# A change to a kernel

A Trainium2 kernel in raw Bass. Each change is traced through the code before it is run; then its result is given, and at the end why.

## The inputs

From the reference program:

~~~python
D_MODEL = 1024
BATCH = 1
SEQ = 1024
DEPTH = 1
CHUNK = 64
Q_BLOCK = 128
SGU_CHUNK = 128
HEAD_DIM = 64
D_ATTN = D_MODEL // 2
N_ATTN_HEADS = D_ATTN // HEAD_DIM
D_SGU = D_MODEL // 2
SGU_GROUP_DIM = 64
N_SGU_GROUPS = D_SGU // SGU_GROUP_DIM
D_MIX = D_ATTN + D_SGU
D_IN = 3 * D_ATTN + N_ATTN_HEADS + 2 * D_SGU
D_FF = -(-8 * D_MODEL // (3 * 256)) * 256
EPS = 1e-6
CTX_LEN = 256
GRID_W = 64
N_HEADS = 16
N_KV_HEADS = 4
GROUP = N_HEADS // N_KV_HEADS
HEAD_DIM_2 = D_MODEL // N_HEADS
ATTN_WIDTH = N_HEADS * HEAD_DIM_2
KV_WIDTH = N_KV_HEADS * HEAD_DIM_2
WINDOW = 128
ROPE_BASE = 10000.0
CONV_WIDTH = D_MODEL
CONV_SIZE = 3
N_EXPERTS = 16
EXPERT_FF = D_MODEL
CAPACITY_FACTOR = 2
N_MOD = 6
IN_WIDTH = ATTN_WIDTH + 2 * KV_WIDTH + 3 * CONV_WIDTH + 2 * D_MODEL
NEG_INF = -1e30
_drawn_inputs = setup_inputs
def setup_inputs(seed=0):
    out = dict(first_inputs(seed))
    for name, value in second_inputs(seed + 1).items():
        if name != "x":
            out[name + "_2"] = value
    return out
def setup_inputs(seed=0):
    import zlib
    import numpy as np
    out = dict(_drawn_inputs(seed))
    spreads = {}
    factors = {'sgu_ln_g': 4.874,
     'sgu_ln_b': 8.0,
     'ctx_2': 20.699,
     'b_mod_2': 3.038,
     'norm1_g_2': 7.39,
     'attn_sink_2': 8.0,
     'norm2_g_2': 51.621,
     'final_norm_g_2': 7.518,
     'c_ctx_2': 5.181,
     'w_proj_attn_2': 3.121}
    for name, (base, spread) in spreads.items():
        noise = np.random.default_rng([zlib.crc32(name.encode()), seed]).standard_normal(out[name].shape)
        drawn = base * np.exp(spread * noise) if base else spread * noise
        out[name] = jnp.asarray(drawn.astype(out[name].dtype))
    for name, factor in factors.items():
        out[name] = (out[name] * factor).astype(out[name].dtype)
    return out
~~~

## The kernel

This version passes the check below. Parts that the changes do not touch are left out, as marked.

~~~python
from contextlib import ExitStack
import numpy as np
import concourse.bass as bass
from concourse import mybir
F32 = mybir.dt.float32
F32R = mybir.dt.float32r
U32 = mybir.dt.uint32
ALU = mybir.AluOpType
ACT = mybir.ActivationFunctionType
AX = mybir.AxisListType
KB = 256
EPS = 1e-6
NEG = -1.0e30
NT = 8
SLAB = 204.25
AR0 = 48
SHARED = {
    "pe_once": "f_acc vec_turned kc_acc ws_turned sg_acc top_turned top_reversed tn_turned pc_acc",
    "act_once": "act_in kc_out_a ws_out_a sink_exp",
# ... lines 20 to 29 stand in the diff
    "high": "x_high at_high zu_high xn2_high h_high md_high tn_high o2_high y_high m2_high xe_high hb_high",
    "low": "x_low at_low zu_low xn2_low h_low o2_low y_low m2_low hb_low xe_low md_low tn_low",
    "s_acc": "s1_acc s2_acc", "s_max": "s1_max s2_max", "s_exp": "s1_exp s2_exp",
# ... lines 33 to 40 left out
    "load8": "cb_in0 e_raw9 wd_in0 xr_in0", "load9": "cb_in1 e_raw10 wd_in1 xr_in1",
    "load0": "x_in0 h_in0 q_in0", "load10": "cs_in ws_in wd_in2 k_in", "mod0": "mod_raw0 wd_in3 y_back0", "mod1": "mod_raw1 wd_in4 y_back1", "ln_dma": "ln_in wd_in5 grow_in",
# ... lines 43 to 48 stand in the diff
class Marks:
    def __init__(self, new_sem):
# ... lines 51 to 61 left out
    def then_inc(self, sem, by):
        return self
class Engine:
    def __init__(self, name, e, marks):
        self.name, self.e, self.marks, self.seen = name, e, marks, {}
        self.turn, self.freed, self.kept = 0, [None] * 8, ()
    def did(self, name, *key):
        return self._counted(name, key, 1)
    def landed(self, name, *key):
        return self._counted(name, key, 16)
# ... lines 72 to 78 left out
    def wait_ge(self, name, *key):
        m = self.marks
        if self.e is None:
            return
        value = m.value[(name, *key)] if key or name[-1] != "~" else m.counted(name)
        sem = m.sem(name)
        if self.seen.get(sem.name, 0) < value:
            self.e.wait_ge(sem, value)
            self.seen[sem.name] = value
# ... lines 88 to 94 left out
    def take(self, b, *freed_by):
        if self.freed[b]:
            self.wait_ge(*self.freed[b])
        self.freed[b] = freed_by
# ... lines 99 to 104 left out
    def tensor_tensor(self, o, a, b, op):
        return Unsent() if self.e is None else self.e.tensor_tensor(o, a, b, op)
# ... lines 107 to 136 left out
    def dma_start(self, o, i):
        return Unsent() if self.e is None else self.e.dma_start(o, i)
# ... lines 139 to 152 left out
def tile128(i):
    return slice(i * 128, (i + 1) * 128)
# ... lines 155 to 162 left out
):
    ctx = ExitStack()
    with ctx:
# ... lines 166 to 169 left out
        x1_dram, x2_dram, xh_dram, xa_dram, y_dram, sa_dram, sc_dram = (
            nc.dram_tensor(f"{n}_scratch", [1024, 1024], F32, kind="Internal").ap()
# ... lines 172 to 322 left out
        bank_of = {}
        def feat_group(pe, n, mt, h, rhs, sem, key, freed_by, ready=None):
            H, L = w_split(n)
            b = pe.bank(*freed_by)
            bank_of[(sem, *key)] = b
            pe.wait_ge("w_low", n)
            c = tile128(mt)
            for k in range(8):
                if ready:
                    pe.wait_ge(*ready(k))
# ... lines 333 to 345 left out
        def ps(sem, *key):
            return PS[:, bank_of.get((sem, *key), 0), :]
# ... lines 348 to 595 left out
        S1 = [[ar(80 + 8 * j + 4 * a, 1024) for a in range(2)] for j in range(2)]
# ... lines 597 to 796 left out
        x1 = ar(96, 8, 1024)
# ... lines 798 to 973 left out
        def merge_act(act):
            act.wait_ge("sg_out", 7)
            for i in range(NT):
# ... lines 977 to 979 left out
            for i in range(0, NT, 2):
# ... lines 981 to 983 left out
            for i in range(NT):
                act.wait_ge("zu_turned", i)
                act.activation(mz[0][:, :, tile128(i)], turned("zu_turned", i), ACT.Copy).then_inc(*act.did("zu_high", i))
            for c in range(2):
                w_high(act, W_O + c + 2)
                for i in range(NT):
                    if c and i >= 4:
                        xn_high(act, "B11", i - 4)
                        xn_high(act, "B21", i - 4)
# ... lines 993 to 998 stand in the diff
                        root_of(act, ssum[:, 0:4], "x1", 0)
                        gu_high(act, 0, "P1")
                        gu_high(act, 0, "P2")
        def x1_mean(dve, h):
            dve.wait_ge("act_junk~", "x1", 4 * h + 3, 1)
            sums4(dve, 4 * h, True)
            mean_of(dve, ssum[:, 4 * h:4 * h + 4], 1024, "x1", h)
        def merge_dve(dve):
# ... lines 1007 to 1017 left out
            for i in range(1, NT, 2):
# ... lines 1019 to 1021 left out
            for i in range(NT):
# ... lines 1023 to 1025 left out
            for c in range(2):
                w_low(dve, W_O + c + 2)
                for i in range(NT):
                    if c and i >= 4:
                        xn_low(dve, "B11", i - 4)
                        xn_low(dve, "B21", i - 4)
                        if i == 4:
                            gu_low(dve, 0, "P6")
                            gu_low(dve, 0, "P7")
                    xs = x1[:, i, half512(c)]
# ... lines 1036 to 1041 stand in the diff
                        for i_ in range(4):
                            xt1_scale(dve, i_)
                        gu_low(dve, 0, "P1")
                        gu_low(dve, 0, "P2")
        def merge_pool(pool):
            pool.wait_ge("zu_low", 7)
            pool.dma_start(x1, x[0].rearrange("(i p) n -> p i n", p=128)).then_inc(*pool.landed("x_again"))
            pool.dma_start(ffn_row, ffn_norm_g[0].partition_broadcast(128)).then_inc(*pool.landed("x_again"))
# ... lines 1050 to 1056 stand in the diff
        modr, modc = ar(96, 6, 128), ar(102, 2, 128)
        biasr, n1r, n2r = ar(99, 6, 128), ar(103, 128), ar(103.5, 128)
# ... lines 1059 to 1141 left out
        GU_ORDER = "P1 P6 P2 P7 P5 P4 P3".split()
        GU_B = {"P1": "B11", "P2": "B21", "P3": "B22", "P4": "T4", "P5": "T1", "P6": "T2", "P7": "T3"}
# ... lines 1144 to 1147 left out
        S_of = {S: ar(144 + 2 * n, 4, 128) for n, S in enumerate(("S1", "S2", "S3", "S4"))}
        ho = [ar(112, 1024), ar(116, 1024)]
        u2, u3 = ar(124, 512), ar(126, 512)
        def xn_source(T, i):
            a, b = half512(0), half512(1)
            return {"B11": x1[:, i, a], "B21": x1[:, i, b], "B22": x1[:, i + 4, b], "T1": x1[:, i, a],
                    "T3": x1[:, i + 4, a], "T2": t2[i], "T4": x1[:, i, b]}[T]
        def xn_ready(T, i):
            if T[0] == "B":
                return "xt1_scaled", i + 4 * (T == "B22")
            return ("xt1_diff_v", i) if T == "T1" else ("xt1_diff_p", T, i)
# ... lines 1159 to 1165 stand in the diff
            dve.wait_ge("xt1_scaled", i + 4)
            dve.wait_ge("xn2_turned", "B11", i)
            dve.tensor_tensor(x1[:, i, 0:512], x1[:, i + 4, 0:512], x1[:, i, 0:512], ALU.subtract).then_inc(*dve.did("xt1_diff_v", i))
        def xn_diff_pool(pool, T, i):
            a, b = half512(0), half512(1)
            pool.wait_ge("xt1_diff_v", i)
            if T == "T3":
                pool.tensor_tensor(x1[:, i + 4, a], x1[:, i + 4, b], x1[:, i + 4, a], ALU.subtract).then_inc(*pool.did("xt1_diff_p", T, i))
            elif T == "T2":
                pool.tensor_tensor(t2[i], x1[:, i + 4, b], x1[:, i, a], ALU.subtract).then_inc(*pool.did("xt1_diff_p", T, i))
            else:
                pool.wait_ge("xt1_diff_p", "T2", i)
                pool.wait_ge("xn2_turned", "B21", i)
                pool.tensor_tensor(x1[:, i, b], t2[i], x1[:, i, b], ALU.subtract).then_inc(*pool.did("xt1_diff_p", T, i))
# ... lines 1180 to 1201 left out
        def gu_high(act, c, P):
            if c == 22:
                return
            m = 7 * c + GU_ORDER.index(P)
            act.wait_ge(f"w_raw{(W_GU + c) % 2}", W_GU + c)
            if P in ("P6", "P7", "P5", "P3"):
                act.wait_ge("gu_sum", c, {"P6": "S2", "P7": "S3", "P5": "S1", "P3": "S4"}[P])
            if m < 8:
                act.wait_ge(*w_done.get(W_O + 2 + m // 4, ("w_low", 0)))
            else:
                act.wait_ge("gu_acc", (m - 8) // 7, GU_ORDER[(m - 8) % 7])
            act.activation(gu_split(c, P)[0], gu_source(c, P), ACT.Copy).then_inc(*act.did("w_high", W_GU + c, P))
        def gu_low(dve, c, P):
            if c == 22:
                return
            H, L = gu_split(c, P)
            dve.wait_ge("w_high", W_GU + c, P)
            dve.tensor_tensor(L, gu_source(c, P), H.bitcast(F32), ALU.subtract).then_inc(*dve.did("w_low", W_GU + c, P))
            if P == "P3":
                dve.named("w_low", W_GU + c)
        def gu_sums(pool, c):
# ... lines 1223 to 1227 left out
            for S, P, a, b, op in (("S1", "P5", a21, a22, ALU.add), ("S2", "P6", S_of["S1"], a11, ALU.subtract),
# ... lines 1229 to 1231 left out
                if S == "S2":
                    pool.wait_ge("gu_sum", c, "S1")
                if S == "S4":
                    pool.wait_ge("gu_sum", c, "S2")
                pool.tensor_tensor(S_of[S], a, b, op).then_inc(*pool.did("gu_sum", c, S))
        def gu_product(pe, c, P):
            H, L = gu_split(c, P)
            Bh, Bl = XN[GU_B[P]]
            if P == "P2":
                bank_of["gu_acc", c, P] = bank_of["gu_acc", c, "P1"]
                pe.wait_ge("gu_silu", c, "s1")
            elif P == "P3":
                bank_of["gu_acc", c, P] = bank_of["gu_acc", c, "P5"]
                pe.wait_ge("gu_up", c, "C22")
            else:
                bank_of["gu_acc", c, P] = pe.bank(*{"P1": ("gu_silu", c, 0), "P6": ("gu_up", c, "U2"), "P7": ("gu_up", c, "U3"),
                                                    "P5": ("gu_up", c, "C12"), "P4": ("gu_up", c, "C21")}[P])
            pe.wait_ge("w_low", W_GU + c, P)
            pe.wait_ge("xn2_low", GU_B[P], 3)
            for k in range(4):
                t = mm3(pe, ps("gu_acc", c, P), (H[:, k, :], L[:, k, :]), (Bh[:, k, :], Bl[:, k, :]),
                        k == 0 and P not in ("P2", "P3"), k == 3, **(dict(skip_group_check=True) if P in ("P2", "P3") else {}))
            t.then_inc(*pe.did("gu_acc", c, P))
            if c == 21 and P in ("P5", "P3"):
                w_done[W_GU + 20 + (P == "P3")] = ("gu_acc", c, P)
        def gu_s1(c):
            return ar(120, 512) if c else sil[1]
        def gu_first(act, c):
            act.wait_ge("gu_acc", c, "P1")
            if c:
                act.wait_ge("gu_up", c - 1, "U2")
            act.activation(gu_s1(c), ps("gu_acc", c, "P1"), ACT.Copy).then_inc(*act.did("gu_silu", c, "s1"))
        def gu_silu0(act, c):
            act.wait_ge("gu_acc", c, "P2")
            if c:
                act.wait_ge("h_out", c - 1, 0)
            act.activation(sil[0], ps("gu_acc", c, "P2"), ACT.Silu).then_inc(*act.did("gu_silu", c, 0))
# ... lines 1269 to 1271 left out
        def gu_u2(dve, c):
            dve.wait_ge("gu_silu", c, "s1")
            dve.wait_ge("gu_acc", c, "P6")
            dve.tensor_tensor(u2, ps("gu_acc", c, "P6"), gu_s1(c), ALU.add).then_inc(*dve.did("gu_up", c, "U2"))
        def gu_u3(dve, c):
            dve.wait_ge("gu_up", c, "U2")
            dve.wait_ge("gu_acc", c, "P7")
            dve.tensor_tensor(u3, ps("gu_acc", c, "P7"), u2, ALU.add).then_inc(*dve.did("gu_up", c, "U3"))
        def gu_c22(dve, c):
            dve.wait_ge("gu_up", c, "U3")
            dve.wait_ge("gu_acc", c, "P5")
            if c >= 2:
                dve.wait_ge(f"h_st{c % 2}", c - 2)
            dve.tensor_tensor(ho[c % 2][:, 512:1024], ps("gu_acc", c, "P5"), u3, ALU.add).then_inc(*dve.did("gu_up", c, "C22"))
        def gu_c21(dve, c):
            dve.wait_ge("gu_acc", c, "P4")
            dve.tensor_tensor(ho[c % 2][:, 0:512], u3, ps("gu_acc", c, "P4"), ALU.subtract).then_inc(*dve.did("gu_up", c, "C21"))
        def gu_c12(dve, c):
            dve.wait_ge("gu_acc", c, "P3")
            if c:
                dve.wait_ge("h_out", c - 1, 1)
            dve.tensor_tensor(sil[1], ps("gu_acc", c, "P3"), u2, ALU.add).then_inc(*dve.did("gu_up", c, "C12"))
        def gu_gated(pool, c):
            for h in range(2):
# ... lines 1296 to 1298 left out
                pool.tensor_tensor(v, v, sil[h], ALU.mult).then_inc(*pool.did("h_out", c, h))
            pool.wait_ge("h_out", c, 1)
# ... lines 1301 to 1326 left out
        t_all, s_all = ar(64, 11, 512), ar(112, 11, 512)
# ... lines 1328 to 1330 left out
        CHUNKS = [(0, 4), (4, 4), (8, 3)]
# ... lines 1332 to 1339 left out
        H_AT = {(P, t): j for j, (P, t, b) in enumerate(H_RING)}
        W_AT = {(P, t): j for j, (P, t, b) in enumerate(W_RING)}
        def dn_step(P, t):
            return 11 * DN_ORDER.index(P) + t
        def h_block(b, t0, nt):
            r0 = 128 * (t0 + 11 * (b[2] == "2"))
            return h_dram[r0:r0 + 128 * nt, half512(int(b[1]) - 1)]
        def w_block(b, t0, nt):
            r0 = 128 * (t0 + 11 * (b[1] == "2"))
            return w_down[0][r0:r0 + 128 * nt, half512(int(b[2]) - 1)]
        def blocks(v):
            return v.rearrange("(t p) n -> p t n", p=128)
        def h_ring_load(sp, j):
# ... lines 1353 to 1357 left out
            sp.dma_start(h_slot[s_], h_block(b, t, 1)).then_inc(*sp.landed(f"h_in{s_}", "d", j))
        def w_ring_load(sp, j):
            (P, t, b), s_ = W_RING[j], ring_slot(j)
            if ring_before(j) is not None:
                P_, t_, _ = W_RING[ring_before(j)]
                sp.wait_ge("h_low", dn_step(P_, t_), "B")
                if P_ == "P1":
                    sp.wait_ge("x2_half", "T1", t_ // 4)
            sp.dma_start(w_slot[s_], w_block(b, t, 1)).then_inc(*sp.landed(f"wd_in{s_}", "d", j))
        def rest_load(sp):
            sp.wait_ge("gu_acc", 21, "P3")
            sp.dma_start(h_rest, h_block("A11", 8, 3).rearrange("(t p) n -> p t n", p=128)).then_inc(*sp.landed("rest_in"))
            sp.dma_start(w_rest, w_block("B22", 8, 3).rearrange("(t p) n -> p t n", p=128)).then_inc(*sp.landed("rest_in"))
        ASIDE = [("S1", 0), ("S1", 1), ("S1", 2), ("S3", 0), ("S2", 0), ("S2", 1), ("S2", 2), ("T3", 0),
# ... lines 1372 to 1376 left out
        def aside_load(sp, S, c):
            n, (t0, m) = ASIDE.index((S, c)), CHUNKS[c]
            if n >= 2:
                sp.wait_ge("x2_half", *ASIDE[n - 2])
            if n == 1:
                sp.wait_ge("w_low", W_GU + 20)
            src = w_block("B12", t0, m) if S == "T3" else h_block({"S1": "A22", "S2": "A11", "S3": "A21"}[S], t0, m)
            sp.dma_start(places_aside[n % 2][:, 0:m, :], blocks(src)).then_inc(*sp.landed(f"aside{n % 2}", S, c))
# ... lines 1385 to 1391 left out
        def w_last_load(sp, t):
# ... lines 1393 to 1396 left out
            sp.dma_start(w_slot[t % 4], w_block("B22", t, 1)).then_inc(*sp.landed(f"wd_in{t % 4}", "last", t))
        def ffn_sp(sp):
# ... lines 1399 to 1407 left out
            sp.wait_ge("rows_st")
            sp.wait_ge("w_low", W_GU + 21)
# ... lines 1410 to 1418 stand in the diff
            sp.wait_ge("gu_acc", 21, "P4")
# ... lines 1420 to 1430 stand in the diff
                    if h_free(j) == n:
                        h_ring_load(sp, j)
# ... lines 1433 to 1436 left out
                if n == SUM_AT["T3", 2]:
                    sp.wait_ge("x2_half", "T3", 2)
# ... lines 1439 to 1442 left out
            w_load(sp, W_V2)
            for t in range(4, 11):
# ... lines 1445 to 1456 stand in the diff
            pe.kept += (bank_of["gu_acc", 0, "P7"],)
            for i in range(4):
                turn_xn(pe, "T4", i)
# ... lines 1460 to 1469 stand in the diff
        def dn_bank(P, i):
            return i + 4 * (P in ("P5", "P3"))
        def down_pe(pe):
            for P in DN_ORDER:
                added = P in ("P2", "P3")
                for t in range(11):
# ... lines 1476 to 1478 left out
                    for i in range(4):
                        b = dn_bank(P, i)
                        if t == 0:
                            pe.take(b, *(("dn_s1", i) if P == "P1" else ("x2_half", DN_TAKEN[P], i)))
# ... lines 1483 to 1490 left out
        def ffn_act(act):
            gu_high(act, 0, "P5")
            root_of(act, ssum[:, 4:8], "x1", 1)
            for P in "P4 P3".split():
                gu_high(act, 0, P)
            gu_first(act, 0)
            gu_silu0(act, 0)
            for T in "T1 B22 T3 T2 T4".split():
# ... lines 1499 to 1501 left out
            act.activation(cc[:, 0, :], vcol(V_C), ACT.Silu).then_inc(*act.did("act_in", "silu_c0"))
            act.activation(cc[:, 1, :], vcol(V_CC), ACT.Silu).then_inc(*act.did("act_in", "silu_c"))
# ... lines 1504 to 1510 stand in the diff
                for P in "P2 P7 P5 P4 P3".split():
                    gu_high(act, c + 1, P)
# ... lines 1513 to 1518 left out
        def added(S, t):
            c = t // 4
            if S in ("T2", "T4", "S4"):
                return f"dn_add_{S[0]}{'0bc'[c]}", S, c
            return "x2_half", S, c
        def dn_source(n, x):
            P, t = DN_ORDER[n // 11], n % 11
            if x == "A":
                if P in ("P5", "P6", "P3"):
                    return s_all[:, t, :], added({"P5": "S1", "P6": "S2", "P3": "S4"}[P], t)
# ... lines 1529 to 1540 left out
        def dn_highs(act, n):
            for x, ring in (("A", hs), ("B", ws)):
                v, ready = dn_source(n, x)
                act.wait_ge(*ready)
                if n >= 4:
                    act.wait_ge("dn_acc", n - 4, 3)
                else:
                    act.wait_ge("gu_acc", 21, "P1" if x == "A" else "P2")
# ... lines 1549 to 1552 left out
        def dn_lows(dve, n):
            for x, ring in (("A", hs), ("B", ws)):
                H, L = ring[n % 4]
                dve.wait_ge("h_high", n, x)
                if x == "B" and n >= 66:
                    dve.scalar_tensor_tensor(L, dn_source(n, x)[0], -1.0, H.bitcast(F32), ALU.mult, ALU.subtract).then_inc(
                        *dve.did("h_low", n, x))
                else:
                    dve.tensor_tensor(L, dn_source(n, x)[0], H.bitcast(F32), ALU.subtract).then_inc(*dve.did("h_low", n, x))
        def ring_rows(at_, P, ring, sem, c):
            t0, m = CHUNKS[c]
            js = [at_[P, t0 + a] for a in range(m)]
            return ring(ring_slot(js[0]), m), [(f"{sem}{ring_slot(j)}", "d", j) for j in js]
        def dn_sum(dve, S, c):
            t0, m = CHUNKS[c]
            sv, tv, aside = s_all[:, t0:t0 + m, :], t_all[:, t0:t0 + m, :], None
            if S != "T1":
                aside = places_aside[ASIDE.index((S, c)) % 2][:, 0:m, :]
# ... lines 1571 to 1577 stand in the diff
                out_, a, b, op, ready = sv, aside, sv, ALU.subtract, [("h_low", dn_step("P5", t0 + m - 1), "A")]
            elif c == 2:
                v, ready = h_rest if S == "S3" else w_rest, [("rest_in",)]
                out_, a, b, op = v, v, aside, ALU.subtract
            else:
                v, ready = ring_rows(H_AT, "P7", h_ring, "h_in", c) if S == "S3" else ring_rows(W_AT, "P7", w_ring, "wd_in", c)
                out_, a, b, op = v, v, aside, ALU.subtract
            for event in ready:
                dve.wait_ge(*event)
            if S != "T1":
                dve.wait_ge(f"aside{ASIDE.index((S, c)) % 2}", S, c)
            dve.tensor_tensor(out_, a, b, op).then_inc(*dve.did("x2_half", S, c))
        def dn_negate(act, c):
            t0, m = CHUNKS[c]
            v = t_all[:, t0:t0 + m, :]
            act.wait_ge("h_low", dn_step("P6", t0 + m - 1), "B")
# ... lines 1594 to 1598 left out
        def dn_squares(act, c, tiles):
            for i in tiles:
                q = SQ_ORDER.index((c, i))
                act.wait_ge("x2_half", SQ_READY[c, i // 4 * 4], i % 4)
# ... lines 1603 to 1634 left out
        def ffn_dve(dve):
            x1_mean(dve, 1)
            gu_low(dve, 0, "P5")
            inverse_of(dve, ssum[:, 4:8], rs8[:, 4:8], "x1", 1)
# ... lines 1639 to 1641 left out
            for P in "P4 P3".split():
                gu_low(dve, 0, P)
            for i in range(4):
                xn_low(dve, "T1", i)
            for T in "B22 T3 T2 T4".split():
                for i in range(4):
                    xn_low(dve, T, i)
            gu_u2(dve, 0)
# ... lines 1650 to 1657 stand in the diff
            for c in range(1, 22):
                qs = mod_at(c)
                gu_u2(dve, c)
                for P in "P1 P6 P2".split():
                    gu_low(dve, c + 1, P)
# ... lines 1663 to 1665 left out
                for P in "P7 P5".split():
                    gu_low(dve, c + 1, P)
                gu_c22(dve, c)
                gu_low(dve, c + 1, "P4")
                for q in qs[1:-2]:
                    mod_add(dve, q)
                if c == 21:
# ... lines 1673 to 1685 stand in the diff
                if c == 19:
                    rows_dve(dve)
# ... lines 1688 to 1705 left out
        def dn_result(dve, what):
            for i in range(4):
                if what == "C11":
                    dve.wait_ge("dn_acc", dn_step("P2", 10), i)
                    dve.wait_ge("x1_back", "first")
                    xs = x2[:, i, half512(0)]
                    dve.tensor_tensor(xs, PS[:, i, :], xs, ALU.add).then_inc(*dve.did("x2_half", "C11", i))
                elif what == "U2":
                    dve.wait_ge("dn_acc", dn_step("P6", 10), i)
                    dve.wait_ge("dn_s1", i)
                    dve.tensor_tensor(dU2[:, i, :], dU2[:, i, :], PS[:, i, :], ALU.subtract).then_inc(*dve.did("x2_half", "U2", i))
                elif what == "U2_in":
                    dve.wait_ge("x2_half", "U2", i)
                    dve.wait_ge("x1_back", "second")
                    xs = x2[:, i, half512(1)]
                    dve.tensor_tensor(xs, xs, dU2[:, i, :], ALU.add).then_inc(*dve.did("x2_half", "U2_in", i))
                elif what == "U3":
                    dve.wait_ge("dn_acc", dn_step("P7", 10), i)
                    dve.wait_ge("x2_half", "U2", i)
                    dve.tensor_tensor(dU3[:, i, :], PS[:, i, :], dU2[:, i, :], ALU.add).then_inc(*dve.did("x2_half", "U3", i))
                elif what == "U3_in":
                    dve.wait_ge("x2_half", "U3", i)
                    dve.wait_ge("x1_back", "last")
                    xs = x2[:, i + 4, half512(1)]
                    dve.tensor_tensor(xs, xs, dU3[:, i, :], ALU.add).then_inc(*dve.did("x2_half", "U3_in", i))
                elif what == "U3_in0":
                    dve.wait_ge("x2_half", "U3", i)
                    dve.wait_ge("x1_back", "last")
                    xs = x2[:, i + 4, half512(0)]
                    dve.tensor_tensor(xs, xs, dU3[:, i, :], ALU.add).then_inc(*dve.did("x2_half", "U3_in0", i))
                elif what == "C22":
                    dve.wait_ge("x2_half", "U3_in", i)
                    xs = x2[:, i + 4, half512(1)]
                    dve.wait_ge("dn_acc", dn_step("P5", 10), i)
                    dve.tensor_tensor(xs, xs, PS[:, i + 4, :], ALU.subtract).then_inc(*dve.did("x2_half", "C22", i))
                elif what == "C21":
                    dve.wait_ge("x2_half", "U3_in0", i)
                    xs = x2[:, i + 4, half512(0)]
                    dve.wait_ge("dn_acc", dn_step("P4", 10), i)
                    dve.tensor_tensor(xs, PS[:, i, :], xs, ALU.add).then_inc(*dve.did("x2_half", "C21", i))
                else:
                    dve.wait_ge("x2_half", "U2_in", i)
                    xs = x2[:, i, half512(1)]
                    dve.wait_ge("dn_acc", 76, i)
                    dve.tensor_tensor(xs, xs, PS[:, i + 4, :], ALU.subtract).then_inc(*dve.did("x2_half", "C12", i))
        def down_dve(dve):
            sums = {n: what for what, n in SUM_AT.items()}
# ... lines 1753 to 1762 stand in the diff
                if n == 37:
                    dve.wait_ge("act_junk~", "cx", 1, 1)
# ... lines 1765 to 1792 left out
                    modulate_dve(dve, n // 2 - 32)
        def row_load(pool, dst, j, c, sem):
# ... lines 1795 to 1800 stand in the diff
            for c in range(22):
                gu_sums(pool, c + 1)
# ... lines 1803 to 1806 left out
                    rows_pool_in(pool)
                if c == 20:
# ... lines 1809 to 1815 stand in the diff
            t0, m = CHUNKS[c]
            if S == "T2":
                pool.wait_ge("h_low", dn_step("P5", t0 + m - 1), "B")
                v, src = t_all[:, t0:t0 + m, :], w_block("B22", t0, m)
            elif S == "T4":
                pool.wait_ge("dn_neg", "T4", c)
                v, src = t_all[:, t0:t0 + m, :], w_block("B21", t0, m)
            else:
                pool.wait_ge("h_low", dn_step("P6", t0 + m - 1), "A")
                v, src = s_all[:, t0:t0 + m, :], h_block("A12", t0, m)
            event = added(S, t0)
            pool.dma_add(v, blocks(src)).then_inc(*pool.landed(*event))
        def down_pool(pool):
            pool.wait_ge("h_low", 12, "B")
            pool.dma_start(x2[:, 0:4, 0:512], x1_dram[0:512, 0:512].rearrange("(i p) n -> p i n", p=128)).then_inc(
# ... lines 1831 to 1840 left out
            pool.dma_start(x2[:, 0:4, 512:1024], x1_dram[0:512, 512:1024].rearrange("(i p) n -> p i n", p=128)).then_inc(
# ... lines 1842 to 1847 left out
            pool.dma_start(x2[:, 4:8, :], x1_dram[512:1024, :].rearrange("(i p) n -> p i n", p=128)).then_inc(
                *pool.landed("x1_back", "last"))
            pool.wait_ge("x2_half", "U3", 3)
            pool.dma_start(sqB, rows_dram[1, 2560:3072].partition_broadcast(128)).then_inc(*pool.landed("sqrow_b"))
# ... lines 1852 to 1872 left out
        def x2_store(pool, i):
            pool.wait_ge("x2_half", *(("C21", i - 4) if i >= 4 else ("C12", i)))
# ... lines 1875 to 1881 left out
        def modulate_pool(pool, i):
            pool.wait_ge("xt2_scaled", i)
            pool.tensor_tensor(x2[:, i, :], x2[:, i, :], sh1row, ALU.add).then_inc(*pool.did("xt2", i))
# ... lines 1885 to 1891 left out
        def md_high(act, what, i, k0):
            act.wait_ge("md_turned", what, i, k0)
            if what == "c":
                act.wait_ge("x2_half", "C21", 3)
# ... lines 1896 to 1911 left out
        def tn_diff_dve(dve, i):
            dve.wait_ge("xt2", i)
            dve.wait_ge("xt2", i + 4)
            dve.wait_ge("md_turned", "x", i, 0)
            dve.tensor_tensor(x2[:, i, 0:512], x2[:, i + 4, 0:512], x2[:, i, 0:512], ALU.subtract).then_inc(*dve.did("tn_diff_v", i))
        def tn_diff_pool(pool, T, i):
            a, b = half512(0), half512(1)
            pool.wait_ge("tn_diff_v", i)
            if T == "T3":
                pool.wait_ge("md_turned", "x", i + 4, 0)
                pool.tensor_tensor(x2[:, i + 4, a], x2[:, i + 4, b], x2[:, i + 4, a], ALU.subtract).then_inc(*pool.did("tn_diff_p", T, i))
            elif T == "T2":
                pool.wait_ge("h_low", 76, "B")
                pool.tensor_tensor(tb[i], x2[:, i + 4, b], x2[:, i, a], ALU.subtract).then_inc(*pool.did("tn_diff_p", T, i))
            else:
                pool.wait_ge("tn_diff_p", "T2", i)
                pool.wait_ge("tn_turned", "T2", i)
                pool.tensor_tensor(tb[i], tb[i], x2[:, i, b], ALU.subtract).then_inc(*pool.did("tn_diff_p", T, i))
# ... lines 1930 to 1932 left out
        def tn_high(act, T, i):
            act.wait_ge("tn_turned", T, i)
            if T == "T2":
                act.wait_ge("tn_turned", "T3", 3)
                act.wait_ge("tn_diff_p", "T2", 3)
            if T == "T4":
                act.wait_ge("tn_turned", "T1", 3)
                act.wait_ge("tn_diff_p", "T4", 3)
# ... lines 1941 to 1979 left out
        def md_turn(pe, i):
            pe.wait_ge("xt2", i)
# ... lines 1982 to 2005 left out
        def st_sum(c):
# ... lines 2007 to 2014 left out
        def st_sums(e, c):
# ... lines 2016 to 2022 left out
            for S, P, a, b, op in (("S1", "P5", a21, a22, ALU.add), ("S2", "P6", SB["S1"], a11, ALU.subtract),
# ... lines 2024 to 2026 left out
                if S == "S2":
                    e.wait_ge(st_sum(c), c, "S1")
                if S == "S4":
                    e.wait_ge(st_sum(c), c, "S2")
                e.tensor_tensor(SB[S], a, b, op).then_inc(*e.did(st_sum(c), c, S))
        def st_high(act, c, P):
# ... lines 2033 to 2035 left out
            if P in ST_SUM:
                act.wait_ge(st_sum(c), c, ST_SUM[P])
# ... lines 2038 to 2084 left out
        def st_dst_free(e, c, q):
# ... lines 2086 to 2112 left out
            elif j:
                e.wait_ge("zmul", j - 1, half)
# ... lines 2115 to 2171 left out
        def zb_gate(pool, m, h):
# ... lines 2173 to 2176 left out
            pool.tensor_tensor(v, v, ub[h], ALU.mult).then_inc(*pool.did("zmul", m, h))
        def conv_taps(dve, m, step):
            y = yb[m % 2]
            w0, w1, w2_ = (vecT[:, V_CW + 8 * s_ + m:V_CW + 8 * s_ + m + 1] for s_ in range(3))
            if step == 0:
                dve.wait_ge("zmul", m, 0)
                dve.wait_ge("zmul", m, 1)
# ... lines 2184 to 2187 left out
                else:
                    dve.wait_ge("g_st0", 3)
                    dve.wait_ge("g_st1", 3)
# ... lines 2191 to 2213 left out
        def residual_load(sp, i):
            if i == 0:
                sp.wait_ge("o2_acc", 15)
                sp.dma_start(growb, final_norm_g.partition_broadcast(128)).then_inc(*sp.landed("grow_in"))
# ... lines 2218 to 2228 left out
        def second_sp(sp):
            w_load(sp, W_ST)
            w_load(sp, W_ST + 1)
            for i in range(NT):
                sp.wait_ge("xt2", i)
# ... lines 2234 to 2239 left out
            sp.wait_ge("zmul", 7, 1)
# ... lines 2241 to 2245 left out
            sp.wait_ge("st_acc", LAST, "P6")
# ... lines 2247 to 2366 left out
        def second_dve(dve):
# ... lines 2368 to 2425 left out
            for c in range(1, NST):
                kind, j = ST[c]
                if c == C_AT["b", 0]:
                    dve.wait_ge("g_st2", 3)
                    dve.wait_ge("g_st3", 3)
# ... lines 2431 to 2461 left out
                if c == LAST:
                    y_low(dve, 0, 0)
# ... lines 2464 to 2469 stand in the diff
                x2_store(pool, i)
            for i in (7, 0, 1, 2, 3):
# ... lines 2472 to 2475 left out
            for T in "T2 T4".split():
# ... lines 2477 to 2499 left out
        sinkr, esk = sm(16), sm(16)
# ... lines 2501 to 2503 left out
        on = sil
        q2t = ar(0, 8, 8, 128)
        yl_raw = [ar(76, 8, 512), ar(92, 8, 512)]
        yl_of = [rr(76, 8, 512), rr(92, 8, 512)]
# ... lines 2508 to 2517 left out
        def y_load(sp, h):
            if h == 0:
                sp.wait_ge("y_st1", 7)
            sp.dma_start(yl_raw[h], y_dram[:, half512(h)].rearrange("(k p) n -> p k n", p=128)).then_inc(*sp.landed(f"y_back{h}"))
        def yh_of(h, k):
            return yh[8 * h + k]
        def y_high(act, h, k):
# ... lines 2525 to 2530 left out
            else:
# ... lines 2532 to 2541 stand in the diff
            i, pr, j = s // 8, s // 4 % 2, s % 4
            return i, pr, j, (8 * pr + j, 8 * pr + 4 + j)
        def keys2(i):
            return ["c0", "c1"] + list(range(max(0, i - 1), min(NT, i + 2)))
# ... lines 2546 to 2569 left out
        def qk2(pe, s):
# ... lines 2571 to 2575 left out
            k0, k1 = max(0, i - 1), min(NT, i + 2)
# ... lines 2577 to 2584 left out
            t.then_inc(*pe.did("s2_acc", s))
# ... lines 2586 to 2609 left out
        def sums2(pe, g):
            b = 4 + pe.turn % 2
            pe.turn += 1
            pe.take(b, "o2_out", g)
            bank_of["o2_sums", g] = b
# ... lines 2615 to 2618 left out
        def fill_part(pe, p, k1):
            n, k = p // 4, 2 * (p % 4) + k1
            w, h = W_PC + n // 2, n % 2
            H, L = w_split(w)
# ... lines 2623 to 2629 stand in the diff
                w_done[w] = ("pc_acc", n)
        def mix_pe(pe):
            pe.wait_ge("k_in")
            pe.wait_ge(*v2_out(4))
# ... lines 2634 to 2652 stand in the diff
                    sums2(pe, s // 4 - 1)
            values2(pe, 15)
            sums2(pe, 15)
            pe.turn = 0
        def p2_evacuate(e, s, c):
# ... lines 2658 to 2664 left out
            p = PS[:, bank_of.get(("p2_turned", s, c), 4), 0:512 if c < 2 else 256].rearrange("p (k n) -> p k n", n=128)
# ... lines 2666 to 2701 left out
        def max2(dve, s):
            i, pr, j, heads = step2(s)
            n = 128 * len(keys2(i))
            for a in range(2):
                h = heads[a]
                m1 = mx[:, (2 * s + a) % 32:(2 * s + a) % 32 + 1]
                dve.wait_ge("s2_acc", s)
# ... lines 2709 to 2714 left out
                dve.tensor_scalar(nms[:, i % 2, h:h + 1], m1, sinkr[:, h:h + 1], -1.0, ALU.max, ALU.mult).then_inc(
                    *dve.did("s2_shift", s, a))
        def row_sums2(dve, g):
            i, hs = g // 2, slice(8 * (g % 2), 8 * (g % 2) + 8)
            dve.wait_ge("s2_exp", 4 * g + 3, 1)
            dve.tensor_tensor(esk[:, hs], sinkr[:, hs], nms[:, i % 2, hs], ALU.add).then_inc(*dve.did("sink_arg", g))
# ... lines 2721 to 2737 left out
        def mix_dve(dve):
            dve.wait_ge("amask")
            dve.wait_ge("sink_in")
            max2(dve, 0)
            y_low(dve, 0, 2)
            y_low(dve, 0, 3)
            for s in range(NS2):
                if s >= 12 and s % 8 == 4:
                    w_low(dve, W_PC + s // 8 + 1)
                if s + 1 < NS2:
                    max2(dve, s + 1)
# ... lines 2749 to 2755 stand in the diff
                    o2_normed(dve, s // 4 - 1)
                if s % 4 == 3:
                    pc_take(dve, s // 4)
        def mix_masks(pool):
# ... lines 2760 to 2765 left out
                               pattern=[[1, 128]], channel_multiplier=-1).then_inc(*pool.did("amask", 0))
            pool.affine_select(out=amask[:, 512:640], in_=amask[:, 512:640], compare_op=ALU.is_ge, fill=NEG, base=0,
# ... lines 2768 to 2776 stand in the diff
                    pool.wait_ge("o2_rinv", g)
                    if g:
# ... lines 2779 to 2839 left out
        def proj_dve(dve):
            for h in range(2):
                if h:
                    w_low(dve, W_PA + 1)
                for k in range(8):
                    if h == 0 and k == 2:
                        dve.wait_ge("o2_acc", 15)
                        dve.wait_ge("s2_acc", 63)
# ... lines 2848 to 2872 left out
        def proj_pool(pool):
            pool.wait_ge("o2_sums", 15)
            pool.wait_ge("rows_st")
            for dst, c in ((g1row, 2), (g2row, 5), (A2row, 4), (sh2row, 3)):
                src = rows_dram[0:1, 1024 * c:1024 * c + 1024]
                pool.dma_start(dst, src.partition_broadcast(128).rearrange("p a n -> p (a n)")).then_inc(*pool.landed("grows_in"))
# ... lines 2879 to 2942 left out
        def out2_pe(pe):
# ... lines 2944 to 2950 left out
            for what, *part in ROUTE:
# ... lines 2952 to 2966 left out
                elif what == "route":
                    k0, k1 = part
# ... lines 2969 to 2978 left out
                elif what == "pair":
# ... lines 2980 to 2984 left out
                    pe.transpose(PS[0:32, bank_of["aff_turned",], tile128(i)], aff2[:, i, :], ident).then_inc(*pe.did("aff_turned", i))
# ... lines 2986 to 3089 left out
                    pool.tensor_tensor(v, v, sh2row, ALU.add).then_inc(*pool.did("hx2_last"))
# ... lines 3091 to 3526 left out
def kernel(**inputs):
# ... lines 3528 to 3534 left out
    for name in _INS + ["cos", "sin"]:
        a = _np.ascontiguousarray(cos if name == "cos" else sin if name == "sin" else inputs[name])
        arrays[f"in_{name}_dram"] = a
        args.append(nc.dram_tensor(f"in_{name}_dram", a.shape, _mybir.dt.from_np(a.dtype), kind="ExternalInput").ap())
    for i, (shape, dtype) in enumerate(_OUTS):
        dt = _mybir.dt.from_np(_np.dtype(dtype))
        args.append(nc.dram_tensor(f"out_{i}_dram", shape, dt, kind="ExternalOutput").ap())
# ... lines 3542 to 3545 left out
~~~

## The check

Each version is built for the chip and then run in the instruction-level simulator with its race detector on. The run must end, and the outputs must be finite and agree with the reference within bounds. A version can fail by a data race, a semaphore race, a deadlock, NaN or inf, wrong values, a read of memory that it has not written, or a refusal by the build. The simulator fills memory that was never written with NaN and refuses most reads of bytes that still belong to an earlier tile. The race detector takes semaphore waits and drains, with what follows from them, as order. Queue order serves between TensorE's matmuls and transposes, except in the row-tile case below; on another engine it does not order a compute instruction's write after an earlier compute instruction's read, whatever the distance. It also counts as data races, when nothing orders them, two engines on one PSUM bank and 32-partition quadrant, reads included; two matmuls from different row tiles of one tiling mode into one bank and quadrant; and two Pool instructions in which different Q7 cores both read or both write the same 16 partitions, the cores being counted from each operand's start partition. A wait on an engine's compute instruction covers its earlier compute instructions. Most reads of SBUF or PSUM bytes last written under another tensor's name are refused, padding included.

## Change 1, to the kernel above

~~~diff
--- before.py
+++ after.py
@@ -20,10 +20,10 @@
     "dve_once": "setup_bs setup_vec gate gate_c kc_out_v ws_masked ws_out_v zb_clear rows_sum rows_gain "
                 "st_sum_v softmax lg_raw lg_shifted lc_out wr_gain sh2_spread a2_cols top top_idf top_taken chosen idx_out "
                 "cx_scaled cx_shifted xt2_scaled x2_last",
-    "pool_once": "xt2 gu_sum h_out hx2_last st_sum zmul tn_diff_p",
+    "pool_once": "xt2 gu_sum h_out hx2_last st_sum zmul tn_diff_p y_low_p",
     "rows_dma": "rows_in xrows_in", "grow_dma": "sqrow_a crows_in", "sqrow_dma": "sqrow_b", "x1_dma": "x1_back cx_in",
     "mod_st00": "mod_st00 x2s0", "mod_st01": "mod_st01 x2s1", "mod_st10": "mod_st10 x2s2", "mod_st11": "mod_st11 x2s3",
-    "g_st0": "x2s4 g_st0", "g_st1": "x2s5 g_st1", "g_st2": "x2s6 g_st2", "g_st3": "x2s7 g_st3",
+    "g_st0": "x1s4 x2s4 g_st0", "g_st1": "x1s5 x2s5 g_st1", "g_st2": "x1s6 x2s6 g_st2", "g_st3": "x1s7 x2s7 g_st3",
     "scaled_a": "at_scaled_a zu_scaled_a",
     "scaled_v": "x_scaled at_scaled_v zu_scaled_v xt1_scaled xt1_diff_v",
     "scaled_p": "at_scaled_p xt1_diff_p",
@@ -43,6 +43,7 @@
     "xast0": "xa_st0 dn_add_T0 rope_st0", "xast1": "xa_st1 dn_add_Tb rope_st1", "xast2": "xa_st2 dn_add_Tc rope_st2",
     "xhst0": "xh_st0 dn_add_S0 x2n_st0", "xhst1": "xh_st1 dn_add_Sb x2n_st1", "xhst2": "xh_st2 dn_add_Sc",
     "w_raw0": "w_raw0 rest_in", "w_raw1": "w_raw1 aside1", "x_dma": "wd_in6", "y_dma": "wd_in7", "st0": "y_st0 h_st0 pc_st0", "st1": "y_st1 h_st1 pc_st1",
+    "gl0": "gl0 ct_in1", "gl1": "gl1 ct_in2",
     "x_row_sums": "x1_half x2_half", "rope_step": "rope_swap rope_cos rope_sin",
 }
 SEM_OF = {event: sem for sem, events in SHARED.items() for event in events.split()}
@@ -993,6 +994,8 @@
                         if i == 4:
                             gu_high(act, 0, "P6")
                             gu_high(act, 0, "P7")
+                        if i == 7:
+                            gu_high(act, 1, "P1")
                     act.wait_ge("x1_half", c, i)
                     square(act, x1[:, i, half512(c)], ssq[:, i, c:c + 1], "x1", i, c)
                     if (c, i) == (1, 3):
@@ -1036,6 +1039,8 @@
                     dve.wait_ge("wo_acc", c, 1, i)
                     dve.wait_ge("x_again")
                     dve.tensor_tensor(xs, PS[:, i, :], xs, ALU.add).then_inc(*dve.did("x1_half", c, i))
+                    if (c, i) == (1, 7):
+                        gu_low(dve, 1, "P1")
                     if (c, i) == (1, 3):
                         x1_mean(dve, 0)
                         inverse_of(dve, ssum[:, 0:4], rs8[:, 0:4], "x1", 0)
@@ -1050,7 +1055,8 @@
             gu_sums(pool, 0)
             for i in range(NT):
                 pool.wait_ge("x1_half", 1, i)
-                pool.dma_start(x1_dram[tile128(i), :], x1[:, i, :]).then_inc(*pool.landed(f"x1_st{i // 4}"))
+                pool.dma_start(x1_dram[tile128(i), :], x1[:, i, :]).then_inc(
+                    *pool.landed(f"x1s{i}" if i >= 4 else "x1_st0"))
         cc = sm(2, 8)
         accs = [[ar(96, 512), ar(98, 512)], [ar(100, 512), ar(102, 512)]]
         mraw = [ar(104, 2, 512), ar(108, 2, 512)]
@@ -1159,7 +1165,7 @@
         def xt1_scale(dve, i):
             dve.wait_ge("rstd", "x1", i // 4)
             dve.wait_ge("x_again")
-            dve.wait_ge(f"x1_st{i // 4}")
+            dve.wait_ge(f"x1s{i}" if i >= 4 else "x1_st0")
             dve.scalar_tensor_tensor(x1[:, i, :], x1[:, i, :], rs8[:, i:i + 1], ffn_row, ALU.mult, ALU.mult).then_inc(
                 *dve.did("xt1_scaled", i))
         def xn_diff_dve(dve, i):
@@ -1410,9 +1416,11 @@
             for t in range(8):
                 h_ring_load(sp, t)
                 w_ring_load(sp, t)
+        CT_IN = "ct_in ct_in1 ct_in2".split()
         def down_sp(sp):
             sp.wait_ge("gu_acc", 21, "P7")
-            sp.dma_start(t_all, blocks(w_block("B12", 0, 11))).then_inc(*sp.landed("ct_in"))
+            for c, (t0, m) in enumerate(CHUNKS):
+                sp.dma_start(t_all[:, t0:t0 + m, :], blocks(w_block("B12", t0, m))).then_inc(*sp.landed(CT_IN[c]))
             for j in range(8, 10):
                 h_ring_load(sp, j)
                 w_ring_load(sp, j)
@@ -1420,11 +1428,16 @@
             sp.wait_ge("gu_up", 21, "C12")
             sp.wait_ge("h_st0", 20)
             sp.wait_ge("h_st1", 21)
-            sp.dma_start(s_all, blocks(h_block("A21", 0, 11))).then_inc(*sp.landed("aside0"))
             for n in range(66):
                 for k in range(12):
                     if aside_free(k) == n:
-                        aside_load(sp, *ASIDE[k])
+                        S, c = ASIDE[k]
+                        if S == "S1":
+                            t0, m = CHUNKS[c]
+                            if k >= 2:
+                                sp.wait_ge("x2_half", *ASIDE[k - 2])
+                            sp.dma_start(s_all[:, t0:t0 + m, :], blocks(h_block("A21", t0, m))).then_inc(*sp.landed(f"aside{k % 2}"))
+                        aside_load(sp, S, c)
                 for j in range(10, 44):
                     if in_rest(j):
                         continue
@@ -1445,12 +1458,14 @@
                 w_last_load(sp, t)
         def ffn_pe(pe):
             gu_product(pe, 0, "P1")
+            gu_product(pe, 1, "P1")
+            pe.kept = early = (bank_of["gu_acc", 1, "P1"],)
             gu_product(pe, 0, "P2")
             for T in "T1 B22 T3".split():
                 for i in range(4):
                     turn_xn(pe, T, i)
             gu_product(pe, 0, "P5")
-            pe.kept = (bank_of["gu_acc", 0, "P5"],)
+            pe.kept += (bank_of["gu_acc", 0, "P5"],)
             for i in range(4):
                 turn_xn(pe, "T2", i)
             gu_product(pe, 0, "P7")
@@ -1460,10 +1475,11 @@
             for P in "P6 P4".split():
                 gu_product(pe, 0, P)
             gu_product(pe, 0, "P3")
-            pe.kept = ()
+            pe.kept = early
             for c in range(1, 22):
-                for P in GU_ORDER:
+                for P in GU_ORDER[c == 1:]:
                     gu_product(pe, c, P)
+                    pe.kept = ()
                 for m in mod_done(c - 1):
                     mod_sum_pe(pe, m)
         DN_TAKEN = {"P1": "dn_s1", "P2": "C11", "P5": "C22", "P6": "U2", "P7": "U3", "P4": "C21", "P3": "C12"}
@@ -1504,7 +1520,8 @@
             for c in range(22):
                 if c:
                     gu_first(act, c)
-                gu_high(act, c + 1, "P1")
+                if c:
+                    gu_high(act, c + 1, "P1")
                 gu_high(act, c + 1, "P6")
                 if c:
                     gu_silu0(act, c)
@@ -1571,7 +1588,7 @@
             if S == "T1":
                 v, ready = ring_rows(W_AT, "P1", w_ring, "wd_in", c)
                 out_, a, b, op = tv, v, tv, ALU.subtract
-                ready.append(("ct_in",))
+                ready.append((CT_IN[c],))
             elif S == "S1":
                 out_, a, b, op, ready = sv, sv, aside, ALU.add, []
             elif S == "S2":
@@ -1650,8 +1667,7 @@
             gu_u3(dve, 0)
             gu_c22(dve, 0)
             gu_c21(dve, 0)
-            for P in "P1 P6".split():
-                gu_low(dve, 1, P)
+            gu_low(dve, 1, "P6")
             gu_c12(dve, 0)
             for P in "P2 P7 P5 P4 P3".split():
                 gu_low(dve, 1, P)
@@ -1673,13 +1689,12 @@
                     dn_lows(dve, 0)
                     dn_lows(dve, 1)
                 gu_c21(dve, c)
-                if c == 21:
-                    dn_lows(dve, 2)
                 gu_low(dve, c + 1, "P3")
                 for q in qs[2:-1]:
                     mod_add(dve, q)
                 gu_c12(dve, c)
                 if c == 21:
+                    dn_lows(dve, 2)
                     dn_lows(dve, 3)
                 for q in qs[-1:]:
                     mod_add(dve, q)
@@ -1753,10 +1768,10 @@
             results = {24: "C11", 46: "U2", 48: "U2_in", 57: "U3", 58: "U3_in", 59: "C22", 62: "U3_in0", 68: "C21"}
             for n in range(4, 77):
                 dn_lows(dve, n)
+                if n in results:
+                    dn_result(dve, results[n])
                 if n in sums:
                     dn_sum(dve, *sums[n])
-                if n in results:
-                    dn_result(dve, results[n])
                 if n in (27, 29):
                     h2_sum(dve, 0, n - 27)
                     h2_sum(dve, 0, n - 26)
@@ -1795,6 +1810,7 @@
             src = rows_dram[j:j + 1, 1024 * c:1024 * c + 1024]
             pool.dma_start(dst, src.partition_broadcast(128).rearrange("p a n -> p (a n)")).then_inc(*pool.landed(sem))
         def ffn_pool(pool):
+            pool.wait_ge("xt1_diff_v", 3)
             for T in "T3 T2 T4".split():
                 for i in range(4):
                     xn_diff_pool(pool, T, i)
@@ -1809,7 +1825,8 @@
                     rows_pool_out(pool)
             pool.wait_ge("gu_acc", 21, "P3")
             pool.wait_ge("x1_st0")
-            pool.wait_ge("x1_st1")
+            for i in range(4, NT):
+                pool.wait_ge(f"x1s{i}")
             pool.wait_ge("h_out", 21, 1)
             pool.dma_start(sqA, rows_dram[1, 2048:2560].partition_broadcast(128)).then_inc(*pool.landed("sqrow_a"))
         def dn_add(pool, S, c):
@@ -2464,6 +2481,7 @@
                     y_low(dve, 0, 1)
                 st_c12(dve, c)
         def second_pool(pool):
+            pool.dma_start(sinkr, attn_sink_2[0].rearrange("a b -> (a b)").partition_broadcast(128)).then_inc(*pool.landed("sink_in"))
             for i in (4, 5, 6):
                 modulate_pool(pool, i)
             for i in range(4):
@@ -2532,10 +2550,12 @@
                 for x in range(4):
                     act.wait_ge(f"g_st{x}", 7)
             act.activation(yh_of(h, k), yl_raw[h][:, k, :], ACT.Copy).then_inc(*act.did("y_high", h, k))
-        def y_low(dve, h, k):
-            dve.wait_ge("y_high", h, k)
-            dve.tensor_tensor(yl_of[h][:, k, :], yl_raw[h][:, k, :], yh_of(h, k).bitcast(F32), ALU.subtract).then_inc(
-                *dve.did("y_low", h, k))
+        def y_low_of(h):
+            return "y_low_p" if h else "y_low"
+        def y_low(e, h, k):
+            e.wait_ge("y_high", h, k)
+            e.tensor_tensor(yl_of[h][:, k, :], yl_raw[h][:, k, :], yh_of(h, k).bitcast(F32), ALU.subtract).then_inc(
+                *e.did(y_low_of(h), h, k))
         def y_parts(s):
             return [(n // 8, n % 8) for n in (2 * s + 4, 2 * s + 5)] if s < 6 else []
         def step2(s):
@@ -2623,7 +2643,7 @@
             if k == 0:
                 pe.take(6, "pc_out", n)
             pe.wait_ge("w_low", w)
-            pe.wait_ge("y_low", h, k)
+            pe.wait_ge(y_low_of(h), h, k)
             t = mm3(pe, PS[:, 6, :], (H[:, k, :], L[:, k, :]), (yh_of(h, k), yl_of[h][:, k, :]), k == 0, k == 7)
             if k == 7:
                 t.then_inc(*pe.did("pc_acc", n))
@@ -2634,19 +2654,21 @@
             pe.wait_ge(*v2_out(5))
             pe.wait_ge("kc_out_a")
             pe.wait_ge("kc_out_v")
-            for b in range(4, 8):
-                pe.take(b, "s2_acc", 0)
             qk2(pe, 0)
             for s in range(NS2):
                 j = s % 4
+                if s == 0:
+                    for k1 in range(2):
+                        fill_part(pe, 0, k1)
                 if s + 1 < NS2:
                     qk2(pe, s + 1)
                 if s and j == 0:
                     values2(pe, s // 4 - 1)
-                fill_part(pe, s, 0)
                 turn2(pe, s, 0)
                 turn2(pe, s, 1)
-                fill_part(pe, s, 1)
+                if s:
+                    for k1 in range(2):
+                        fill_part(pe, s, k1)
                 if len(chunks2(s)) == 3:
                     turn2(pe, s, 2)
                 if s > 4 and j == 1:
@@ -2749,7 +2771,8 @@
                 p2_evacuate(dve, s, 1)
                 p2_evacuate(dve, s, 2)
                 for h, k in y_parts(s):
-                    y_low(dve, h, k)
+                    if h == 0:
+                        y_low(dve, h, k)
                 if s % 4 == 3:
                     row_sums2(dve, s // 4)
                 if s > 4 and s % 4 == 1:
@@ -2768,9 +2791,11 @@
                                pattern=[[-1, 128]], channel_multiplier=1).then_inc(*pool.did("amask", 1))
             pool.affine_select(out=amask0[:, 384:512], in_=amask0[:, 384:512], compare_op=ALU.is_ge, fill=NEG, base=0,
                                pattern=[[-1, 128]], channel_multiplier=1).then_inc(*pool.did("amask", 2))
-            pool.dma_start(sinkr, attn_sink_2[0].rearrange("a b -> (a b)").partition_broadcast(128)).then_inc(*pool.landed("sink_in"))
         def mix_pool(pool):
             for s in range(NS2):
+                for h, k in y_parts(s):
+                    if h:
+                        y_low(pool, h, k)
                 if s % 4 == 3:
                     g = s // 4
                     hs = slice(8 * (g % 2), 8 * (g % 2) + 8)
~~~

### Trace

1. The diff in order:
- Names: `y_low_p` joins `pool_once`; `x1s4`..`x1s7` join `g_st0`..`g_st3`; `ct_in1` and `ct_in2` join `gl0` and `gl1`.
- Merge: the split of `gu` chunk 1, `P1`, moves to step (1,7) on ACT and DVE. Stores of x1 tiles 4 to 7 get one semaphore each.
- For tiles 4 to 7, `xt1_scale` waits on its own tile's store.
- `down_sp`: `t_all` and `s_all` are loaded in chunks of 4, 4, 3.
- `ffn_pe`: `gu_product(pe, 1, "P1")` moves ahead of chunk 0 `P2`, with its bank in `kept`.
- `ffn_act` and `ffn_dve` drop the old split; `dn_lows(2)` follows `gu_c12`; `dn_result` precedes `dn_sum`.
- `ffn_pool` gains a wait on `xt1_diff_v` 3 and waits on `x1s4..7`. The `sinkr` load moves to the start of `second_pool`.
- Half 1 of `y_low` moves to Pool. `mix_pe` loses four `take` calls and moves its fills.

2. Stores of x1. Could `xt1_scale(5)` overwrite a row still being stored? The Pool DMA of tile 5 increments `x1s5`, and the DVE waits on `x1s5` before writing. Tiles 0 to 3 still count 64 on `x1_st0`. A later `x2s5` uses the same semaphore from the same Pool queue, and `ffn_pool` waits `x1s4`..`x1s7` before going on. At most one of these DMAs is in flight per semaphore here, so a full 16 means landed data.

3. Early split. For c=1, `P1`, m = 7*1+0 = 7, so `gu_high` takes the `m < 8` branch and waits on `w_done` of `W_O + 2 + 1`. That is the same owner that m = 4, 5, 6 wait for. The call was m = 7 before too. It also waits on `w_raw` of `W_GU + 1`. `P1` is not in the list that needs `gu_sum`, so Pool is not involved. The DVE half waits `w_high` first and is placed after its `x1_half` (1,7) increment, so ACT's next wait on that event can be met.

4. Is the split done twice or skipped? ACT drops it at c=0 through `if c:`, and the DVE list shrinks to `gu_low(dve, 1, "P6")`. It happens once on each. The loader of `W_GU + 1` is in left-out lines; its raw slot has the parity of an earlier matrix whose lows precede this point, and no printed wait makes it depend on later work.

5. Early product. PE order is (0,P1), (1,P1), (0,P2). The second needs `w_low` for (1,P1), issued in the merge, and `xn2_low` B11 3, needed by (0,P1) as well. Its bank is freed by `("gu_silu", 1, 0)`, which needs (1,P2). Could a transpose or chunk 0 product claim that bank and hang? `pe.kept = early` holds it; `+=` keeps it beside the P5 and P7 banks; `pe.kept = early` restores it before c=1. There `GU_ORDER[True:]` starts at P6, which is allocated while the bank is kept. Then `kept` is empty, P2 allocates nothing and reuses P1's bank, and P5 may wait for `gu_silu` 1 0 because P2 is already issued. No cycle.

6. Accumulation. P2 runs without the start flag onto P1's bank. The Trainium skill page on PSUM says a first matmul clears bits across the bank and quadrants; no other group enters that bank between, so P2 adds. `gu_first(1)` reads it and P2 waits for `s1`. Later ring use: m = 15 waits `gu_acc` (1,P1), again the owner of slot 7.

7. `t_all` chunks. Three DMAs land on `ct_in`, `ct_in1`, `ct_in2`; `dn_sum("T1", c)` waits `CT_IN[c]`. Each covers its rows: 0-3, 4-7, 8-10. Other users of `gl0` and `gl1` are left out.

8. `s_all` chunks. k=0 adds 16 for `s_all[0:4]` and 16 for the aside block on `aside0`; the keyed wait is at the second total, base+32, so it needs both. k=1 does this on `aside1`, shared with `w_raw1`; does its new DMA go out before `w_low` of `W_GU+20`? `ffn_sp` already waited for `W_GU + 21`, later on the DVE. k=2 waits `x2_half` of `ASIDE[0]` before either DMA, so the earlier counts are full. All chunks follow the waits on C12 and both h stores, so ho, u2 and u3 under `s_all` are free.

9. DVE reorder. At n=24, C11 needs `dn_acc` for P2's last step, 21; `dn_lows(24)` has already needed 20 through `h_high`. Lows up to 24 are issued, so PE can reach 21. At n=68, C21 needs a step two or more behind. A sum at the same n serves later steps, so placing it second makes no printed cycle. `dn_lows(2)` after `gu_c12` delays only down step 2, while `gu_c12` needs (21,P3), earlier on PE.

10. Pool wait for `xt1_diff_v` 3: the DVE difference needs `xt1_scaled` and `xn2_turned` B11. The stores and `gu_sums(0)` precede the wait on Pool, so nothing needed is behind it.

11. `y_low` on Pool. Both operands are SBUF, which GpSimd may access. `y_parts` gives h=1 for s=2..5, k=0..7. Pool at s=2 does k 0,1, at s=3 does 2,3, then waits `o2_rinv` 0 before 4..7. Is that a cycle? PE fills n=1 at p=4 (k 0,1), 5 (2,3), 6 (4,5), 7 (6,7). `sums2(0)` comes at s=5 after fill 5, which needs only k 2,3. `o2_rinv` 0 comes from the DVE's `row_sums2(0)` at s=3, which needs neither, so Pool resumes, and fill 6 finds its data. `y_low_of` gives PE the Pool semaphore, and the DVE skips h=1, so there is no double subtraction.

12. Removed takes. Banks 4 to 7 lose an upfront wait. `sums2` takes 4 or 5 and `fill_part` takes 6, so these wait for the previous owner at first use. The taking lines of `turn2` and `values2` are left out; `bank_of` keys for `p2_turned` show allocated banks, but bank 7 cannot be shown.

13. Fill at s=0 before `qk2(1)`: needs `w_low` of `W_PC` and `y_low` (0,0),(0,1). `y_low` (0,1) is printed in `second_dve`. The `mix_dve` loop forms `w_low` only from s=12, so `W_PC` comes earlier. Of the PE's work, `max2(1)` then waits only for `qk2(1)`.

14. `sinkr`: written by the moved DMA and first read after `sink_in` in `mix_dve`. Its bytes come from `sm`, the small area; an alias live in the second phase is not visible.

15. No printed line gives a certain fault. The riskiest new access is the early product's held bank, closed by `pe.kept = early` through P6 and the free event after P2. Residual risk is bank 7, the `gl` semaphores and the moved sink load. The forecast is a pass.

Verdict before the run: it passes the check (chance of passing: 77 in 100).

### Result

The version passed the check. It also gave the right result on a Trainium2 chip.

## Why change 1 passed

A near version failed with a semaphore race:

~~~text
SemaphoreRace: DVE (I-8176) waits for semaphore $241 s_aside0 >= 32, which can be met by SP (I-539) (incremented it to 16), SP (I-540) (incremented it to 32) and also by SP (I-540) (incremented it to 32), SP (I-570) (incremented it to 48): on hardware the wait may pass after either.
~~~

From that version to this one:

~~~diff
--- before.py
+++ after.py
@@ -1435,4 +1435,6 @@
                         if S == "S1":
                             t0, m = CHUNKS[c]
+                            if k >= 2:
+                                sp.wait_ge("x2_half", *ASIDE[k - 2])
                             sp.dma_start(s_all[:, t0:t0 + m, :], blocks(h_block("A21", t0, m))).then_inc(*sp.landed(f"aside{k % 2}"))
                         aside_load(sp, S, c)
~~~

The easiest place to break is the chunked load of `s_all`. Each `S1` chunk now has two DMAs on one semaphore: its `s_all` rows, then its aside block. For k=0 they bring `aside0` to 32, and `dn_sum("S1", 0)` waits for 32 before reading both. For k=2 the `s_all` DMA is again on `aside0`, and `aside_load` waits for `x2_half` of `ASIDE[n - 2]` only afterwards.

The new `sp.wait_ge("x2_half", *ASIDE[k - 2])` stands before that DMA. DVE gives `x2_half` for `("S1", 0)` only after its own wait on `aside0`, so nothing of k=2 can add to the count that DVE still awaits.

The near version lacked those two lines. Its message fits: SP I-539 and I-540 raise `s_aside0` to 16 and 32, and I-570, the k=2 `s_all` DMA (the only DMA that the added wait newly holds back), raises it to 48 with nothing ordering it after DVE's wait for 32, nor after both increments that this wait counts.

The deciding rule is in the message and in the Trainium skill's DMA page: with two DMAs in flight on one semaphore, a later one's early engine completions can fill the count before the earlier one has landed. On a chip the near version could thus read stale rows (not run). k=1 is the first aside load on `aside1`, and the earlier `w_raw1` loads were waited for in `ffn_sp`, so it needs no such wait.

The trace in hindsight. The forecast was right. Step 8 decided it: it found two increments of 16 for each `S1` chunk, the keyed wait at base+32, and the `x2_half` wait of `ASIDE[0]` before either k=2 DMA. The near run confirms that line is needed. The weighing in step 15 named the early product's held bank as the riskiest access instead, and left `aside0` out. Steps 4, 7, 12, 13 and 14 rested partly on left-out lines: the loader of `W_GU + 1`, other users of `gl0` and `gl1`, bank 7, where `W_PC` is split, and aliases of `sinkr`. The pass settles these doubts for the checker, and the chip run gave the right result.

To carry over. When one load is split into chunks that share a semaphore with another load, check that every DMA of a later chunk, the first included, is issued only after the consumer's wait on the earlier chunk's count has passed, or after all the increments which that wait counts.
